# A change to a kernel

A Trainium2 kernel in Tile. Each change is traced through the code before it is run; then its result is given, and at the end why.

## The inputs

From the reference program:

~~~python
D_MODEL = 1024
BATCH = 1
SEQ = 512
DEPTH = 1
MEM_LEN = 256
FOX_HEADS = 8
FOX_HEAD_DIM = 64
DSA_HEADS = 8
DSA_HEAD_DIM = 64
IDX_HEADS = 8
IDX_DIM = 64
MEM_HEADS = 4
MEM_HEAD_DIM = 128
BRANCH_WIDTH = 512
N_BRANCHES = 3
D_FF = 2816
ROPE_THETA = 10000.0
Q_BLOCK = 128
TOPK_MAX = 256
EPS = 1e-6
SPLIT_SIZES = (
    BRANCH_WIDTH, BRANCH_WIDTH, BRANCH_WIDTH,
    FOX_HEADS,
    BRANCH_WIDTH, DSA_HEAD_DIM, DSA_HEAD_DIM,
    IDX_HEADS * IDX_DIM, IDX_DIM, IDX_HEADS,
    BRANCH_WIDTH,
    N_BRANCHES * D_MODEL,
)
SPLIT_POINTS = tuple(int(v) for v in np.cumsum(SPLIT_SIZES)[:-1])
D_IN = int(sum(SPLIT_SIZES))
D_MIX = D_MODEL
C_CONV = D_MIX // 2
C_POOL = D_MIX - C_CONV
CONV_HEADS = 8
CONV_WIDTH = 31
POOL_WINDOWS = (2, 4, 8, 16)
N_POOL_GROUPS = len(POOL_WINDOWS)
POOL_GROUP = C_POOL // N_POOL_GROUPS
D_IN_2 = 2 * C_CONV + C_POOL
D_FF_2 = ((8 * D_MODEL // 3 + 255) // 256) * 256
RMS_EPS = 1e-6
LN_EPS = 1e-5
_drawn_inputs = setup_inputs
def setup_inputs(seed=0):
    out = dict(first_inputs(seed))
    for name, value in second_inputs(seed + 1).items():
        if name != "x":
            out[name + "_2"] = value
    return out
def setup_inputs(seed=0):
    import zlib
    import numpy as np
    out = dict(_drawn_inputs(seed))
    spreads = {}
    factors = {'ffn1_norm': 4.72,
     'mix_norm': 4.511,
     'mem_norm': 8.0,
     'fox_q_norm': 8.0,
     'fox_k_norm': 8.0,
     'dsa_q_norm': 8.0,
     'dsa_k_norm': 8.0,
     'mem_q_norm': 8.0,
     'mem_k_norm': 8.0,
     'ffn2_norm': 6.614,
     'b_in_2': 38.186,
     'b_dw_2': 20.163,
     'ln_g_2': 84.683,
     'ln_b_2': 200.0,
     'g_mix_2': 8.0,
     's_pool_2': 8.0,
     'g_ffn_2': 8.0}
    for name, (base, spread) in spreads.items():
        noise = np.random.default_rng([zlib.crc32(name.encode()), seed]).standard_normal(out[name].shape)
        drawn = base * np.exp(spread * noise) if base else spread * noise
        out[name] = __import__('jax').numpy.asarray(drawn.astype(out[name].dtype))
    for name, factor in factors.items():
        out[name] = (out[name] * factor).astype(out[name].dtype)
    return out
~~~

## The kernel

This version passes the check below. Parts that the changes do not touch are left out, as marked.

~~~python
import heapq
from contextlib import ExitStack
import numpy as np
import concourse.bass as bass
import concourse.tile as tile
from concourse import mybir
from concourse._compat import with_exitstack
F32 = mybir.dt.float32
F32R = mybir.dt.float32r
BF = mybir.dt.bfloat16
I32 = mybir.dt.int32
AF = mybir.ActivationFunctionType
ALU = mybir.AluOpType
AX = mybir.AxisListType
P = 128
S = 512
NT = S // P
D = 1024
KB = D // P
FF = 2816
MEM = 256
EPS = 1e-6
LN_EPS = 1e-5
NEG = -1e30
FILL = -3.0e38
TAKEN = -3.3e38
KSEL = 128
CW = 31
RAW = 2
N_PE = 8
N_POOL = 7
DEPTH = 4
ORDER2 = (5, 0, 4, 1, 2, 3)
PM = 8000
SLACK = {'v': -600, 'p': 400, 'a': 200}
LO2 = 3
LO3 = None
BEH = 1
LND = 1500
FD = 1600
E2 = 900
E1 = 2000
YL = 0
LNS = 1000
LOM = None
TOPK = 1900
EX = 4
XA = 6000
XE = 800
XI = 2600
XS = 5000
XR = 0.3
WARM = 1
# ... lines 54 to 59 stand in the diff
AY = (400, 850)
CHUNKS = (8, 8, 6)
O_FQ, O_FK, O_FV, O_FF, O_DQ, O_DK, O_IQ, O_IK, O_MQ, O_G = (
    0, 512, 1024, 1536, 1544, 2056, 2184, 2696, 2768, 3280)
class Later:
    def __init__(self):
        self.now = 0.0
        self.queue = []
        self.n = 0
        self.free = {"v": 0.0, "p": 0.0, "a": 0.0}
        self.beside = []
        self.told = 0.0
        self.extra = 0.0
    def __call__(self, delay, fn, *a):
        self.n += 1
        heapq.heappush(self.queue, (self.now + delay, self.n, fn, a))
    def spend(self, eng, out, rate):
        n = 1
        for k in out.shape[1:]:
            n *= k
        self.free[eng] = max(self.free[eng], self.now) + 60 + rate * n
    def before(self, c):
        self.advance(c + self.told)
        self.told += c
    def advance(self, c):
        c = c or 0
        told = min(self.told, c)
        self.told -= told
        end = self.now + c - told
        while True:
            step = min(end, self.now + 200)
            while self.queue and self.queue[0][0] <= step:
                t, _, fn, a = heapq.heappop(self.queue)
                self.now = max(self.now, t)
                fn(*a)
            self.now = max(self.now, step)
            end, self.extra = end + self.extra, 0.0
            for b in list(self.beside):
                while all(self.free[e] <= self.now - SLACK[e] for e in b[0]):
                    r = next(b[1], self)
                    if r is self:
                        self.beside.remove(b)
                    if r is self or r:
# ... lines 103 to 114 left out
    def work(self, c):
        self.extra += c
    def every(self, period, g):
        def go():
            if next(g, self) is not self:
                self(period, go)
        self(0, go)
    def settle(self):
        while self.queue:
            _, _, fn, a = heapq.heappop(self.queue)
            fn(*a)
later = Later()
class Parts:
    def __init__(self, tiles):
        self.tiles = tiles
# ... lines 130 to 132 left out
def drain(g):
    for c in g:
        later.advance(c)
# ... lines 136 to 140 left out
def weave(main, fill, ratio):
    owed = 0.0
    for c in main:
        later.advance(c)
        owed += ratio * c
        while owed > 0 and fill is not None:
            t = next(fill, None)
            if t is None:
# ... lines 149 to 154 left out
    if fill is not None:
        drain(fill)
# ... lines 157 to 160 left out
def block_pair(ctx: ExitStack, tc: tile.TileContext, I, out, dbg=None):
# ... lines 162 to 164 left out
    consts = ctx.enter_context(tc.tile_pool(name="consts", bufs=1))
    wpool = ctx.enter_context(tc.tile_pool(name="wpool", bufs=3))
    small = ctx.enter_context(tc.tile_pool(name="small", bufs=2))
    psum = ctx.enter_context(tc.tile_pool(name="psum", bufs=1, space=bass.MemoryType.PSUM))
# ... lines 169 to 180 left out
    def bank(i, dtype=F32):
        return psum.tile([P, 512], dtype, name=f"bk{i}", tag=f"b{i}", bufs=1)
# ... lines 183 to 187 left out
    def act(o, i, f=AF.Copy, **k):
        nc.scalar.activation(o, i, f, **k)
        later.spend("a", o, 0.9)
    def tt(o, a, b, op, eng=None):
        (eng or nc.vector).tensor_tensor(out=o, in0=a, in1=b, op=op)
        later.spend("p" if eng else "v", o, 2.3 if eng else 1.06)
    def stt(o, a, s, b, op0, op1):
        later.spend("v", o, 1.17)
        nc.vector.scalar_tensor_tensor(o, a, s, b, op0=op0, op1=op1)
    def f(x):
        return x.bitcast(F32)
# ... lines 199 to 259 left out
            t = wpool.tile([P, 4, 256], F32, name="raw", tag="raw", bufs=RAW)
# ... lines 261 to 269 left out
    def w_prep(i):
        t, nk, c = raws.pop(i)
        hi = wpool.tile([P, 4, 256], F32R, name="whi", tag="whi", bufs=3)
        lo = wpool.tile([P, 4, 256], F32R, name="wlo", tag="wlo", bufs=3)
        if c == 512:
            hi = hi.rearrange("p (a b) c -> p a (b c)", b=2)
            lo = lo.rearrange("p (a b) c -> p a (b c)", b=2)
        act(hi[:, :nk, :c], t[:, :nk, :c])
        eng = nc.gpsimd if lo_eng[0] and i % lo_eng[0] == 0 else None
        tt(lo[:, :nk, :c], t[:, :nk, :c], f(hi)[:, :nk, :c], ALU.subtract, eng)
        parts[i] = (hi, lo)
# ... lines 281 to 297 left out
    ident = consts.tile([P, P], F32, name="ident")
    with tc.high_priority():
        nc.vector.tensor_scalar(ident, io, 0.0, None, op0=ALU.is_equal)
# ... lines 301 to 313 left out
    def rstd(o, s, n, eps, k):
        ms = small.tile([P, 32], F32, name="ms")
        nc.vector.tensor_scalar(ms[:, :k], s, 1.0 / n, eps, op0=ALU.mult, op1=ALU.add)
# ... lines 317 to 366 left out
    mb = [bank(k) for k in range(4)]
    mb = [mb[k % 4][:, k // 4 * MEM:(k // 4 + 1) * MEM] for k in range(KB)]
    for t in range(2):
        for k in range(KB):
            nc.tensor.transpose(mb[k][:, t * P:(t + 1) * P], memt[:, t, k * P:(k + 1) * P], ident)
        if t == 0:
            bk = bank(7)
            nc.tensor.transpose(bk[:, :16], rows0, ident[:16, :16])
# ... lines 375 to 380 left out
    for k in range(KB):
        act(mH[:, k], mb[k], scale=col("mem_norm", k))
        stt(mL[:, k], mb[k], col("mem_norm", k), f(mH)[:, k], ALU.mult, ALU.subtract)
# ... lines 384 to 401 left out
    def x_transpose():
        for k in range(KB):
            b = bank(k % 4)
            for t in range(NT):
                nc.tensor.transpose(b[:, t * P:(t + 1) * P], xt[:, t, k * P:(k + 1) * P], ident)
            def evac(k=k, b=b):
                act(aH[:, k], b, scale=col("ffn1_norm", k))
                nc.vector.tensor_copy(h[:, k], b)
                def lo():
                    stt(aL[:, k], h[:, k], col("ffn1_norm", k), f(aH)[:, k], ALU.mult, ALU.subtract)
                later(700, lo)
# ... lines 413 to 415 left out
    def tok_tile(name, bufs=1):
        return tok_pool[0].tile([P, NT, 256], F32, name=name, tag=name, bufs=bufs)
    def dense_tok(nk, lhs, ntok, ncol, banks, evac):
        nh = nk // 2
        bs = [bank(banks[i % len(banks)]) for i in range(ntok // 2)]
        for s in range(2):
            hi, lo = w_next()
            for t in range(ntok):
                o = bs[t // 2][:, (t % 2) * 256:(t % 2) * 256 + ncol]
                ts = slice(t * P, (t + 1) * P)
                for kk in range(nh):
                    k = s * nh + kk
                    mm(o, lhs[0][:, k, ts], hi[:, kk, :ncol], k == 0 and t % 2 == 0, False)
                    mm(o, lhs[0][:, k, ts], lo[:, kk, :ncol], False, False)
                    mm(o, lhs[1][:, k, ts], hi[:, kk, :ncol], False, k == nk - 1)
                if s and t % 2 == 1 and evac:
                    evac(t // 2, bs[t // 2].rearrange("p (t c) -> p t c", t=2))
                yield nh * 3 * 109
        return bs
    def norm_stages(xs, sqt, y, nt, nh, hd):
        n = nt * nh
        w = slice(0, nh * hd)
        rs = small.tile([P, 32], F32, name="rs")
        def a():
            act(sqt[:, :nt, w], xs[:, :nt, w], AF.Square)
        def b():
            ss = small.tile([P, 32], F32, name="ss")
            nc.vector.tensor_reduce(out=ss[:, :n].rearrange("p (t n) -> p t n", t=nt),
                                    in_=sqt[:, :nt, w].rearrange("p t (n d) -> p t n d", d=hd),
                                    op=ALU.add, axis=AX.X)
            rstd(rs[:, :n], ss[:, :n], hd, EPS, n)
        def c():
            rs3 = rs[:, :n].rearrange("p (t n) -> p t n", t=nt)
            tt(y[:, :nt, w].rearrange("p t (n d) -> p t n d", d=hd),
               xs[:, :nt, w].rearrange("p t (n d) -> p t n d", d=hd),
               rs3[:, :, :, None].to_broadcast([P, nt, nh, hd]), ALU.mult)
        return a, b, c
    def to_T(src, dst, nt, bk_i, eng, gain=None):
        b = bank(bk_i)
        later.work(107 * nt)
        for t in range(nt):
            nc.tensor.transpose(b[:, t * P:(t + 1) * P], src[t] if isinstance(src, list) else src[:, t], ident)
        if eng == "act":
            act(dst, b[:, :nt * P], scale=1.0 if gain is None else gain)
        elif gain is None:
# ... lines 461 to 492 stand in the diff
    def mem_kv():
        for c in range(4):
            xs = tok_tile("xs", 2) if c < 2 else None
            def ev(i, b, c=c, xs=xs):
                for t in range(2):
                    dst = xs[:, t] if c < 2 else vm[:, t, (c - 2) * 256:(c - 1) * 256]
                    act(dst, b[:, t], scale=mrt[:, t:t + 1])
            g = dense_tok(KB, (mH, mL), 2, 256, [4 + c % 2], ev)
            yield from g
            if c < 2:
                y = tok_tile("y", 2)
                na, nb, nn = norm_stages(xs, tok_tile("t"), y, 2, 2, 128)
                later(0, na)
                later(2000, nb)
                later(5000, nn)
                def fin(c=c, y=y):
                    for j in range(2):
                        to_T(y[:, :2, j * P:(j + 1) * P], kmT[:, 2 * c + j], 2, 6 + j, "act")
                later(8000, fin)
    gpair = pp.tile([P, 2, P], F32, name="gpair")
    gcols = consts.tile([P, 2], F32, name="gcols")
    gfx, gmx = gcols[:, 0:1], gcols[:, 1:2]
    def const_cols():
        b = bank(6)
        nc.tensor.transpose(b[:, :60], rows1, ident[:60, :60])
        nc.tensor.transpose(b[:, P:P + 4 * CW], rows2, ident[:4 * CW, :4 * CW])
        nc.vector.tensor_copy(cols, b[:, :60])
        nc.vector.tensor_copy(wd, b[:, P:P + 4 * CW])
    def gain_pairs():
        for e in range(2):
            stt(gpair[:, 0, e * 64:(e + 1) * 64], g_fq, 0.125, g_fk, ALU.mult, ALU.mult)
        stt(gpair[:, 1], g_mq, 128.0 ** -0.5, g_mk, ALU.mult, ALU.mult)
    def gain_cols():
        b = bank(7)
        for e in range(2):
            nc.tensor.transpose(b[:, e * P:(e + 1) * P], gpair[:, e], ident)
            nc.vector.tensor_copy(gcols[:, e:e + 1], b[:, e * P:e * P + 1])
    for t in range(NT):
        later(XS + XI * t, x_square, t)
# ... lines 532 to 539 left out
    act(identr, ident)
    identb = consts.tile([P, P], BF, name="identb")
    nc.vector.tensor_copy(identb, ident)
# ... lines 543 to 554 left out
    def rope_tables():
        with tc.tile_pool(name="rt", bufs=1) as rp:
# ... lines 557 to 566 left out
            nc.vector.tensor_scalar(n, n, MAGIC, None, op0=ALU.add)
            nc.vector.tensor_scalar(n, n, MAGIC, None, op0=ALU.subtract)
            for c in (C1, C2, C3, C4):
                stt(ang, n, -c, ang, ALU.mult, ALU.add)
# ... lines 571 to 573 left out
            stt(n, ang, -1.0, ang, ALU.mult, ALU.max)
            nc.vector.tensor_scalar(n, n, -1.0, float(np.pi / 2), op0=ALU.mult, op1=ALU.add)
# ... lines 576 to 578 left out
    def dense_T(nk, rhs, outs, evac=None, stop=True):
        n = min(4, nk) if nk != 6 else 3
        for s in range(nk // n):
            hi, lo = w_next()
            last = (s + 1) * n == nk
            groups = [range(n)] if not last or n <= 2 else [range(n - 2), range(n - 2, n)]
            for g in groups:
                for m in range(2):
                    for kk in g:
                        k = s * n + kk
                        cs = slice(m * P, (m + 1) * P)
                        mm(outs[m], hi[:, kk, cs], rhs[0][:, k], k == 0, False)
                        mm(outs[m], hi[:, kk, cs], rhs[1][:, k], False, False)
                        last_mm[0] = mm(outs[m], lo[:, kk, cs], rhs[0][:, k], False, k == nk - 1 and stop)
# ... lines 593 to 599 left out
    def stats_a():
        b = bank(6)
# ... lines 602 to 604 left out
    def bcast_r(b):
        for t in range(NT):
            mm(b[:, t * P:(t + 1) * P], rt[:, t:t + 1].to_broadcast([P, P]), ident, True, True)
    def stats_b():
        b = bank(7)
        bcast_r(b)
        act(R, b)
    def h_add(m, b, scale, gain):
        stt(h[:, m], b, scale, h[:, m], ALU.mult, ALU.add)
        if gain is None:
            return
        act(aH[:, m], h[:, m], scale=col(gain, m))
        if m == 0:
            act(acc, h[:, m], AF.Square)
        else:
            sq = scratch[0]()
            act(sq, h[:, m], AF.Square)
            tt(acc, acc, sq, ALU.add, nc.gpsimd)
        stt(aL[:, m], h[:, m], col(gain, m), f(aH)[:, m], ALU.mult, ALU.subtract)
# ... lines 624 to 629 left out
    def rot(n=6):
        bi[0] = (bi[0] + 1) % n
        return bank(bi[0])
    def ffn(first, scale, gain, down=None, beside=None):
        with tc.tile_pool(name="ffn", bufs=2, reuse_waits="tile") as fp:
            b0 = 0
            scratch[0] = lambda: fp.tile([P, S], F32, name="t", tag="t", bufs=2)
            for ci, n in enumerate(CHUNKS):
                hH = fp.tile([P, 8, S], F32R, name="hH", bufs=1)
                hL = fp.tile([P, 8, S], F32R, name="hL", bufs=1)
                for j in range(0, n, 2):
                    G = [rot(), rot()]
                    drain(dense_T(KB, (aH, aL), G))
# ... lines 643 to 658 left out
                    drain(g)
                    for m in range(2):
# ... lines 661 to 663 left out
                        tt(hL[:, j + m], t, f(hH)[:, j + m], ALU.subtract)
# ... lines 665 to 669 left out
                else:
                    for c in range(4):
                        o = [rot(), rot()]
                        drain(dense_T(n, (hH, hL), o,
                                      lambda m, b: h_add(2 * c + m, b, scale, gain if lastc else None)))
# ... lines 675 to 679 left out
    with tc.tile_pool(name="mix", bufs=1, reuse_waits="tile") as mp:
# ... lines 681 to 685 left out
        four = [P, 4, S]
        rest = [dram.tile([P, KB // 2, S], F32, name=f"rest{i}") for i in range(2)]
        for r, t in zip(rest, h.tiles):
            nc.gpsimd.dma_start(r, t)
        h.tiles = None
        xd = mp.tile([P, NT, 208], F32, name="xd")
        h1 = consts.tile(four, F32R, name="h1k", tag="h1")
        dkS = h1[:, 0:2]
        fkL = [h1[:, 2:4], mp.tile([P, 2, S], F32R, name="fkL")]
        ikS = slot("D", [P, 2, S], F32R, "ikS")
        iqS = [slot("A", four, F32R, "iq0"), slot("E", four, F32R, "iq1")]
        work = [mp.tile([P, (t + 1) * P], F32, name=f"work{t}") for t in range(NT)]
        cosq = mp.tile([P, NT, 2, 32], F32, name="cosq")
        sinq = mp.tile([P, NT, 2, 32], F32, name="sinq")
        cosi = cosd[:, :, None, :].to_broadcast([P, NT, 2, 32])
        def ev_tok(dst):
            def ev(i, b):
                for t in range(2):
                    d = dst(2 * i + t)
                    act(d, b[:, t, :d.shape[-1]], scale=rt[:, 2 * i + t:2 * i + t + 1])
            return ev
        def rope_sin(y, tmp, nh, sn):
            y4 = y[:, :, :nh * 64].rearrange("p t (n e d) -> p t n e d", e=2, d=32)
            t4 = tmp[:, :, :nh * 64].rearrange("p t (n e d) -> p t n e d", e=2, d=32)
            for e in range(2):
                tt(t4[:, :, :, e], y4[:, :, :, 1 - e],
                   sn[:, :, e][:, :, None, :].to_broadcast([P, y.shape[1], nh, 32]), ALU.mult, nc.gpsimd)
        def rope_cos(y, o, nh, cs=None, hs=slice(0, NT)):
            n = y.shape[1]
            if cs is None:
                tt(o[:, :, :nh * 64].rearrange("p t (m d) -> p t m d", d=32),
                   y[:, :, :nh * 64].rearrange("p t (m d) -> p t m d", d=32),
                   cosd[:, hs][:, :, None, :].to_broadcast([P, n, nh * 2, 32]), ALU.mult)
            else:
                tt(o[:, :, :nh * 64].rearrange("p t (n d) -> p t n d", d=64),
                   y[:, :, :nh * 64].rearrange("p t (n d) -> p t n d", d=64),
                   cs.rearrange("p t e d -> p t (e d)")[:, :, None, :].to_broadcast([P, n, nh, 64]), ALU.mult)
        ready = {}
        def want(n, *cs):
# ... lines 725 to 731 stand in the diff
                hs = slice(2 * i, 2 * i + 2)
                x2 = xs[:, hs]
                def y2():
                    if i not in y:
                        y[i] = mp.tile([P, 2, 256], F32, name="y", tag="yh", bufs=YB)
                    return y[i]
                def tmp():
                    return mp.tile([P, 2, 256], F32, name="t2", tag="t2", bufs=T2)
                if norm:
                    fns = []
                    def na():
                        fns.extend(norm_stages(x2, tmp(), y2(), 2, nh, hd))
                        fns[0]()
                    later(600, na)
                    later(2400, lambda: fns[1]())
                    later(5600, lambda: fns[2]())
                    src, d = y2, 6600
                else:
                    src, d = lambda: x2, 1000
                if roped:
                    tm = []
                    q = roped == "q"
                    def ra():
                        tm.append(tmp())
                        rope_sin(src(), tm[0], 4, (sinq if q else sind)[:, hs])
                    def rb():
                        rope_cos(src(), y2(), 4, cosq[:, hs] if q else None, hs)
                    def rc():
                        tt(y2(), y2(), tm[0], ALU.add)
                    later(d, ra)
                    later(d + (1500 if q else 0), rb)
                    later(d + 2400, rc)
                    d += 3400
                return d
            dl = {}
            def ev(i, b):
                ev_tok(lambda t: xs[:, t])(i, b)
                dl["d"] = half(i)
            def fin(j=0):
# ... lines 771 to 788 stand in the diff
        def group_d():
            bs = yield from dense_tok(KB, (aH, aL), NT, 208, (0, 1), None)
            stats_a()
            def ev():
                for i in range(2):
                    ev_tok(lambda t: xd[:, t])(i, bs[i].rearrange("p (t c) -> p t c", t=2))
            later(3000, ev)
            later(3500, stats_b)
            later(5000, d1)
            later(6500, d2)
            later(9500, d3)
            later(11500, d4)
            later(17000, d5)
        sm8 = lambda n: small.tile([P, NT, 8], F32, name=n, bufs=1)
        lf = sm8("lf")
        def d1():
            d["tm"] = mp.tile([P, NT, 64], F32, name="dsq", tag="p", bufs=4)
            act(d["tm"], xd[:, :, 0:64], AF.Square)
            gh = g_dq.rearrange("p (e d) -> p e d", e=2)
            for e in range(2):
                ge = gh[:, e][:, None, :].to_broadcast([P, NT, 32])
                go = gh[:, 1 - e][:, None, :].to_broadcast([P, NT, 32])
                stt(cosq[:, :, e], cosd, 0.125, ge, ALU.mult, ALU.mult)
                stt(sinq[:, :, e], sind[:, :, e], 0.125, go, ALU.mult, ALU.mult)
            nc.vector.tensor_scalar(iw, xd[:, :, 192:200], float(8 ** -0.5 * 64 ** -0.5), None, op0=ALU.mult)
            d["fz"] = sm8("fz")
            tt(d["fz"], xd[:, :, 200:208], bf[:, None, :].to_broadcast([P, NT, 8]), ALU.add)
            na = sm8("na")
            stt(na, d["fz"], -1.0, d["fz"], ALU.mult, ALU.min)
            d["ee"] = sm8("ee")
            act(d["ee"], na, AF.Exp)
        def d2():
            d["y"] = mp.tile([P, NT, P], F32, name="dy", tag="p", bufs=4)
            ss = small.tile([P, 32], F32, name="ss")
            nc.vector.tensor_reduce(out=ss[:, :NT], in_=d["tm"], op=ALU.add, axis=AX.X)
            d["rs"] = small.tile([P, 32], F32, name="rs")
            rstd(d["rs"][:, :NT], ss[:, :NT], 64, EPS, NT)
            nc.vector.tensor_copy(d["y"][:, :, 64:128], xd[:, :, 128:192])
            ee = d["ee"]
            uu = sm8("uu")
            nc.vector.tensor_scalar(uu, ee, 1.0, None, op0=ALU.add)
            d["ll"] = sm8("ll")
            act(d["ll"], uu, AF.Ln)
            dd = d["dd"] = sm8("dd")
            nc.vector.tensor_scalar(dd, uu, 1.0, None, op0=ALU.subtract)
            tt(dd, ee, dd, ALU.subtract)
            ru = sm8("ru")
            nc.vector.reciprocal(ru, uu)
            tt(dd, dd, ru, ALU.mult)
        def d3():
            tt(d["ll"], d["ll"], d["dd"], ALU.add)
            nc.vector.tensor_scalar(lf, d["fz"], 0.0, None, op0=ALU.min)
            tt(lf, lf, d["ll"], ALU.subtract)
            y = d["y"]
            tt(y[:, :, :64], xd[:, :, 0:64], d["rs"][:, :NT, None].to_broadcast([P, NT, 64]), ALU.mult)
            tt(y[:, :, :64], y[:, :, :64], g_dk[:, None, :].to_broadcast([P, NT, 64]), ALU.mult)
            d["z"] = mp.tile([P, NT, P], F32, name="dz", tag="p", bufs=4)
            rope_sin(y, d["z"], 2, sind)
        def d4():
            y = d["y"]
            rope_cos(y, y, 2)
            tt(y, y, d["z"], ALU.add)
            d["zz"] = mp.tile([P, 2, NT, P], F32, name="dzz", tag="PT")
            z2 = y.rearrange("p t (n d) -> p t n d", d=64)
            for e in range(2):
                nc.vector.tensor_copy(d["zz"][:, e].rearrange("p t (r d) -> p t r d", d=64),
                                      z2[:, :, e:e + 1].to_broadcast([P, NT, 2, 64]))
        def keys_split(src, dst, bk_i):
            b = bank(bk_i)
            for t in range(NT):
                nc.tensor.transpose(b[:, t * P:(t + 1) * P], src[:, t], ident)
            act(dst[:, 0], b)
            tt(dst[:, 1], b, f(dst)[:, 0], ALU.subtract)
        def d5():
            keys_split(d["zz"][:, 0], dkS, 4)
            keys_split(d["zz"][:, 1], ikS, 5)
            b = bank(7)
            for t in range(NT):
                for s in range(t + 1):
                    mm(b[:, t * 8:(t + 1) * 8], tri if s == t else ones, lf[:, s], s == 0, s == t)
            nc.vector.tensor_copy(c_t, b[:, :32].rearrange("p (t n) -> p t n", t=NT))
        drain(group_d())
        drain(proj_tok("iq", iqS, 0, None, "i", norm=False, banks=(2, 3)))
        drain(proj_tok("iq", iqS, 1, None, "i", norm=False, banks=(0, 1)))
        V = slot("B", [P, NT, 512], F32, "V")
        mqT = slot("C", four, F32, "mqT")
        def fox_v():
            for c in range(2):
                yield from dense_tok(KB, (aH, aL), NT, 256, (0, 1),
                                     ev_tok(lambda t: V[:, t, c * 256:(c + 1) * 256]))
        def mem_q():
            for c in range(2):
                yield from proj_tok("mq", mqT, c, gmx, None, nh=2, hd=128)
        def idx_units():
            for t in range(NT):
                n = (t + 1) * P
                for hd in range(8):
                    b = bank(2 + hd % 2)
                    stack_mm(b[:, :n], iqS[hd // 4][:, hd % 4], hd % 2, ikS[:, 0], ikS[:, 1], slice(t * P, n), n)
                    rl = mp.tile([P, S], F32, name="rl", tag="p", bufs=4)
                    act(rl[:, :n], b[:, :n], AF.Relu)
                    if hd == 0:
                        nc.vector.tensor_scalar(work[t], rl[:, :n], iw[:, t, 0:1], None, op0=ALU.mult)
                    else:
                        stt(work[t], rl[:, :n], iw[:, t, hd:hd + 1], work[t], ALU.mult, ALU.add)
                    yield n * 0.84
                if t:
                    d = work[t][:, t * P:]
                    nc.gpsimd.affine_select(d, d, pattern=[[-1, P]], compare_op=ALU.is_ge, fill=FILL, base=0,
                                            channel_multiplier=1)
        def topk():
            for i in range(KSEL // 8):
                m8 = [small.tile([P, 8], F32, name=f"m8{t}") for t in range(NT)]
                for t in range(1, NT):
                    nc.vector.max(m8[t], work[t])
                    yield
                for t in range(1, NT):
                    nc.vector.match_replace(out=work[t], in_to_replace=m8[t], in_values=work[t], imm_value=TAKEN)
                    yield
            for t in range(1, NT):
                nc.vector.tensor_scalar(work[t], work[t], TAKEN, NEG, op0=ALU.not_equal, op1=ALU.mult)
                yield
            nc.vector.tensor_scalar(work[0], io, 0.0, NEG, op0=ALU.is_gt, op1=ALU.mult)
# ... lines 912 to 917 left out
        def attention(*kinds):
# ... lines 919 to 921 left out
            def s0(i):
                (nkeys, qk, mx, _), hd, t = units[i]
                n = nkeys(t)
                b = bank(2 + i % 2)
                qk(hd, t, b[:, :n])
                nm = small.tile([P, 1], F32, name="nm", bufs=4)
                if mx is None:
                    nc.vector.tensor_reduce(out=nm, in_=b[:, :n], op=ALU.max, axis=AX.X, negate=True)
                    live[i] = (b, nm)
                else:
                    pt = mp.tile([P, S], F32, name="pe", tag="p", bufs=4)
                    nc.vector.tensor_tensor_reduce(out=pt[:, :n], in0=b[:, :n], in1=mx[t], op0=ALU.add, op1=ALU.min,
                                                   scale=-1.0, scalar=3.0e38, accum_out=nm)
                    live[i] = (pt, nm)
            def s1(i):
                (nkeys, _, mx, _), hd, t = units[i]
# ... lines 938 to 941 left out
                act(pt[:, :n], b[:, :n], AF.Exp, bias=nm, scale=-1.0 if mx else 1.0, accum_out=l)
# ... lines 943 to 949 left out
            def s3(i):
                (nkeys, *_), hd, t = units[i]
                pt, l = live[i]
                nk = nkeys(t) // P
                b = bank(4)
                for k in range(nk):
                    nc.tensor.transpose(b[:, k * P:(k + 1) * P], pt[:, k * P:(k + 1) * P], ident)
                live[i] = b
            def s4(i):
                (nkeys, *_), hd, t = units[i]
# ... lines 960 to 965 left out
            for i in range(N + DEPTH + 1):
# ... lines 967 to 969 left out
                if i - DEPTH >= 1 and units[i - DEPTH - 1][2] == NT - 1:
                    (*_, pv), hd, _ = units[i - DEPTH - 1]
# ... lines 972 to 981 left out
        def split_out(pair, b, oH, oL):
            act(oH[:, pair], b)
            tt(oL[:, pair], b, f(oH)[:, pair], ALU.subtract)
        obank = {}
        def causal_pv(val, fin):
            def pv(hd, PT):
                pair, s = divmod(hd, 2)
                if s == 0:
                    obank[pair] = bank(6 + pair % 2)
# ... lines 991 to 993 left out
                if s == 1:
                    fin(pair, b)
# ... lines 996 to 1000 left out
        def mem_pv(hd, PT):
            b = bank(6 + hd % 2)
# ... lines 1003 to 1007 left out
        def two_banks():
            if fill_banks[0]:
                return [bank(i) for i in fill_banks[0]]
            return [rot(4), rot(4)]
        def gate_cols(z):
            for c in range(2):
                def ev(m, b):
                    tt(z[:, 2 * c + m], b, R, ALU.mult)
                    act(z[:, 2 * c + m], z[:, 2 * c + m], AF.Tanh, scale=0.5)
                yield from dense_T(KB, (aH, aL), two_banks(), ev)
        def branch_cols(z, half, first, oH, oL, done=None):
            for c in range(2):
                def ev(m, b):
                    j = 2 * c + m
                    if first:
                        stt(merged[half][:, j], z[:, j], 1.0, b, ALU.add, ALU.mult)
                    else:
                        stt(z[:, j], z[:, j], 1.0, b, ALU.add, ALU.mult)
                        tt(merged[half][:, j], merged[half][:, j], z[:, j], ALU.add, nc.gpsimd)
# ... lines 1027 to 1034 left out
        weave(attention((range(4), lambda t: MEM, mem_qk_mm, None, mem_pv)), g, RATIO0)
        kvx.__exit__(None, None, None)
        fill_banks[0] = None
        kvx2 = tc.tile_pool(name="kv2", bufs=1, side="right", reuse_waits="tile")
        kp2 = kvx2.__enter__()
        aq = kp2.tile([P, 2, 2, S], F32R, name="aq")
        def fox_aug():
            tar = mp.tile([P, NT, 2, 2, P], F32R, name="tar", tag="PT")
            flat = tar.rearrange("p a b c d -> p (a b c d)")
            z = mp.tile([P, S], F32, name="zero", tag="p", bufs=4)
            nc.gpsimd.memset(z, 0.0)
            for i in range(4):
                act(flat[:, i * S:(i + 1) * S], z)
            v = tar.rearrange("p t q s (n r) -> p t q s n r", r=32)
            c4 = c_t.rearrange("p t (s n) -> p t s n", s=2)
            one = ones[:, :32].rearrange("p (t s n) -> p t s n", t=NT, s=2)
            nl = small.tile([P, NT, 8], F32, name="nl")
            nc.vector.tensor_scalar(nl, c_t, -1.0, None, op0=ALU.mult)
            n4 = nl.rearrange("p t (s n) -> p t s n", s=2)
            for s in range(2):
                for q, src in ((0, c4), (1, n4)):
                    o = 0 if q == 0 else 2
                    act(v[:, :, q, s, :, o], src[:, :, s])
                    tt(v[:, :, q, s, :, o + 1], src[:, :, s], f(v[:, :, q, s, :, o]), ALU.subtract)
                    for e in range(2):
                        act(v[:, :, q, s, :, 2 - o + e], one[:, :, s])
            def fin():
                for q in range(2):
                    for s in range(2):
                        b = bank(6 + s, F32R)
                        for t in range(NT):
                            nc.tensor.transpose(b[:, t * P:(t + 1) * P], tar[:, t, q, s], identr)
                        act(aq[:, q, s], f(b))
                ready["aq", 0] = True
            later(12000, fin)
        later(0, fox_aug)
        resting = [dram.tile(four, F32, name=f"sum{i}") for i in range(2)]
        for half in range(2):
            drain(branch_cols(zc[half], half, True, ocH, ocL))
            nc.gpsimd.dma_start(resting[half], merged[half])
# ... lines 1075 to 1082 stand in the diff
        def fox_qk_mm(hd, t, o):
            n = (t + 1) * P
            qs = slice(t * P, n)
            a0 = 32 * (hd % 4)
            if hd == 4 and t == 0:
                restore(0)
            stack_mm(o, fqS[hd // 4][:, hd % 4], hd % 2, fkS[hd // 4][:, hd % 4],
                     fkL[hd // 4][:, hd % 4 // 2], qs, n, False)
            mm(o, aq[a0:a0 + 4, 0, hd // 4, qs], aq[a0:a0 + 4, 1, hd // 4, :n], False, False)
            mm(o[:, t * P:], identb, cmaskb, False, True)
        dqS = [slot("I", four, F32R, "dq0"), consts.tile(four, F32R, name="dq1", tag="h0")]
        oaF = slot("D", four, F32, "oaF")
        za = slot("E", four, F32, "za")
        def dsa_q():
            for c in range(2):
                yield from proj_tok("dq", dqS, c, None, "q")
        causal = lambda t: (t + 1) * P
        fill_banks[0] = (0, 1)
        oa = []
        def fox_out(pair, b):
            act(oaF[:, pair], b)
            if pair == 3:
                oa.append(slot("B", four, F32R, "oaH"))
                oa.append(slot("F", four, F32R, "oaL"))
                for j in range(4):
                    act(oa[0][:, j], oaF[:, j])
                    tt(oa[1][:, j], oaF[:, j], f(oa[0])[:, j], ALU.subtract)
        def branch_a():
            yield from dsa_q()
            yield from gate_cols(za)
            while not oa:
                yield 0
            yield from branch_cols(za, 0, False, *oa)
            z = slot("E", four, F32, "za2")
            yield from gate_cols(z)
            yield from branch_cols(z, 1, False, *oa)
        def dsa_qk_mm(hd, t, o):
            n = (t + 1) * P
            if hd == 0 and t == 0:
                want("dq", 0, 1)
                drain(background)
                restore(1)
            stack_mm(o, dqS[hd // 4][:, hd % 4], hd % 2, dkS[:, 0], dkS[:, 1], slice(t * P, n), n)
# ... lines 1126 to 1133 left out
        want("fq", 0, 1)
        want("fk", 0, 1)
        want("aq", 0)
        weave(attention((range(8), causal, fox_qk_mm, None,
                         causal_pv(lambda hd, k: V[:, k, hd * 64:(hd + 1) * 64], fox_out)),
                        (range(8), causal, dsa_qk_mm, work,
# ... lines 1140 to 1143 left out
        h.tiles = h_tiles()
# ... lines 1145 to 1148 left out
        def mg_split(half, j):
# ... lines 1150 to 1153 left out
            tt(mgL[half][:, j], merged[half][:, j], f(mgH[half])[:, j], ALU.subtract)
        for half in range(2):
            z = slot("E", four, F32, "zb") if half == 0 else mp.tile(four, F32, name="zb1", tag="PT")
            drain(gate_cols(z))
            drain(branch_cols(z, half, False, obH, obL, mg_split))
        later.settle()
        for c in range(4):
            drain(dense_T(KB, (Parts(mgH), Parts(mgL)), [rot(), rot()],
# ... lines 1162 to 1173 left out
    tt(wdl, wd, f(wdh), ALU.subtract)
    def diagonals():
        n = 0
        for tap in T_PE:
            for j in range(4):
                c = tap * 4 + j
                act(dgH[:, tap, j], ident, scale=f(wdh)[:, c:c + 1])
                act(dgL[:, tap, j], ident, scale=wdl[:, c:c + 1])
# ... lines 1182 to 1187 left out
    drain(dg)
    section(4)
    PADU, PADP = 32, 16
    with tc.tile_pool(name="b2", bufs=1, reuse_waits="tile") as bp:
# ... lines 1192 to 1203 left out
        tt(wpL, wp, f(wpH), ALU.subtract)
# ... lines 1205 to 1207 left out
        for j, w in enumerate((2, 4, 8, 16)):
# ... lines 1209 to 1221 left out
        def u_ev(j, o):
# ... lines 1223 to 1228 left out
            def e1():
                stt(u[:, j, PADU:], tb, col("b_in_2", j), sg, ALU.add, ALU.mult)
                act(hl[:, 0], u[:, j])
                later(E2, e2)
            def e2():
                tt(hl[:, 1], u[:, j], f(hl[:, 0]), ALU.subtract)
                uhl[j] = hl
            later(E1, e1)
        begun, done = set(), set()
        nc0 = acc
        def ln_shift():
            later.work(1708)
            b = bank(4)
# ... lines 1242 to 1244 left out
            act(nc0, b, scale=1.0 / 256)
            done.add("c")
        def conv_pe(j):
            later.work(N_PE * 3 * 216)
            b = bank(4 + j % 2)
            uH, uL = uhl[j][:, 0], uhl[j][:, 1]
            for i, tap in enumerate(T_PE):
# ... lines 1252 to 1256 left out
            begun.add(j)
        def conv_pool():
            for j in range(4):
                while j not in uhl:
                    yield True
                for i, tap in enumerate(T_POOL):
                    if i == 0:
                        pc = bp.tile([P, S], F32, name="pc", tag="pc", bufs=1)
                        act(pc, win(u, j, tap), scale=wcol(tap, j))
                    else:
                        pr = bp.tile([P, S], F32, name="pr", tag="pr", bufs=2)
                        act(pr, win(u, j, tap), scale=wcol(tap, j))
                        tt(pc, pc, pr, ALU.add, nc.gpsimd)
# ... lines 1270 to 1272 left out
                tt(pa[:, j], pa[:, j], pc, ALU.add, nc.gpsimd)
                yield
                if j >= 2:
                    while "c" not in done:
                        yield True
                    tt(pa[:, j], pa[:, j], nc0, ALU.subtract, nc.gpsimd)
                done.add(("p", j))
                yield
                if j == 2:
                    for i in range(2):
                        tt(v[:, i], v[:, i], nc0, ALU.subtract, nc.gpsimd)
                        act(u[:, i, PADU:], v[:, i], AF.Square)
                        done.add(("q", i))
                        yield
        def conv_dve():
            for j in range(4):
                while j not in uhl:
                    yield True
                b = [bank(6), bank(7)]
                for i, tap in enumerate(T_DVE):
# ... lines 1293 to 1295 left out
                    else:
                        stt(b[i % 2], win(u, j, tap), wcol(tap, j), b[i % 2], ALU.mult, ALU.add)
# ... lines 1298 to 1300 left out
                for i in range(2):
                    tt(v[:, j], b[i], v[:, j], ALU.add)
                    yield
                done.add(("v", j))
        def steps(g, n):
            for _ in range(n):
# ... lines 1307 to 1314 left out
        ys, pooled = {}, set()
        def pool_mean(j):
# ... lines 1317 to 1319 left out
            while sh < w:
                nx = bp.tile([P, PADP + S], F32, name="pw", tag="pw", bufs=2)
                lo = 2 * sh - 1
                tt(nx[:, lo:], cur[:, lo:], cur[:, lo - sh:PADP + S - sh], ALU.add, nc.gpsimd)
                cur = nx
                sh *= 2
            def fin():
                y = tmp()
                ct = bp.tile([P, 16], F32, name="ct", tag="ct", bufs=2)
                stt(y, cur[:, PADP:], 1.0 / w, pz[:, j, PADP:], ALU.mult, ALU.subtract)
                tt(ct, cur[:, PADP:PADP + 16], icnt[:, j], ALU.mult)
                tt(y[:, :16], ct, pz[:, j, PADP:PADP + 16], ALU.subtract)
# ... lines 1332 to 1334 left out
                def lo():
                    tt(yL, y, f(yH), ALU.subtract)
                    ys[j] = yH, yL
                    later(PM, pool_mm, j)
                later(YL, lo)
            later(later.free["p"] - later.now + FD, fin)
        def pool_mm(j):
            later.work(3 * 216)
            yH, yL = ys[j]
            b = bank(4 + j % 2)
# ... lines 1345 to 1347 left out
            pooled.add(j)
            act(yp[0][:, j], b, scale=col("s_pool_2", j))
            stt(yp[1][:, j], b, col("s_pool_2", j), f(yp[0])[:, j], ALU.mult, ALU.subtract)
# ... lines 1351 to 1363 left out
        for i, j in enumerate(ORDER2):
            o1 = [rot4(), rot4()]
            g = dense_T(KB, (aH, aL), o1)
            if i == 0:
                drain(g)
# ... lines 1369 to 1375 left out
            drain(g)
# ... lines 1377 to 1384 left out
        dm, b5 = bank(4), bank(5)
        def col_sums(o, src, first, last):
            later.work(856)
            with behind():
              for t in range(NT):
                mm(b5[:, o + t:o + t + 1], src[:, t * P:(t + 1) * P], ones[:, 0:1], first and t == 0, last)
        def ln_2():
# ... lines 1392 to 1395 left out
            later.work(854)
# ... lines 1397 to 1400 left out
        def ln_3():
            act(u[:, 3, PADU:], v[:, 3], AF.Square)
            col_sums(8, v[:, 3], False, True)
            later.work(854)
# ... lines 1405 to 1409 left out
            stt(e[:, 4:8], e[:, 0:4], -512.0, e[:, 0:4], ALU.mult, ALU.mult)
            tt(e[:, 8:12], b5[:, 0:4], e[:, 4:8], ALU.add)
            rstd(rt, e[:, 8:12], 512, LN_EPS, NT)
            ln_out()
        def ln_out():
            ts = []
            def a0(j):
                stt(v[:, j], dm, -1.0 / 512, v[:, j], ALU.mult, ALU.add)
            def a1(j):
                tt(v[:, j], v[:, j], b, ALU.mult)
                ts.append(tmp())
                act(ts[j], v[:, j], AF.Silu, scale=col("ln_g_2", j), bias=col("ln_b_2", j))
            def a2(j):
                act(yc[0][:, j], ts[j])
                tt(yc[1][:, j], ts[j], f(yc[0])[:, j], ALU.subtract)
                done.add(("y", j))
            a0(0)
            a0(1)
            later.work(856)
            b = bank(6)
# ... lines 1430 to 1439 left out
        for c in (2, 3):
            drain(dense_T(4, yp, [rot4(), rot4()], lambda m, b: h_add(2 * c + m, b, 1.0, None)))
        kept = [rot4() for _ in range(4)]
        for c in range(2):
            drain(dense_T(4, yp, kept[2 * c:2 * c + 2], stop=False))
        while ("y", 3) not in done:
            later.advance(500)
        for a in range(2):
            o = [bank(4 + i) for i in range(4)] if a else kept
            for s in range(2):
                hi, lo = w_next()
                for m in range(4):
                    cs = slice(m * P, (m + 1) * P)
                    for kk in range(2):
# ... lines 1454 to 1456 left out
                        mm(o[m], lo[:, kk, cs], yc[0][:, k], False, k == 3)
# ... lines 1458 to 1463 left out
    with tc.tile_pool(name="last", bufs=1, side="right", reuse_waits="tile") as lp:
# ... lines 1465 to 1468 left out
        def to_tok():
            stats_b()
            for k in range(KB):
                b = bank(6 + k % 2)
                for t in range(NT):
                    nc.tensor.transpose(b[:, t * P:(t + 1) * P], h[:, k, t * P:(t + 1) * P], ident)
                act(hr[:, :, k * P:(k + 1) * P], b.rearrange("p (t c) -> p t c", t=NT))
        def down(ci, n, hH, hL, lastc):
            if not lastc:
                for c in range(4):
                    def ev(i, b):
                        d = hr[:, 2 * i:2 * i + 2, c * 256:(c + 1) * 256]
                        tt(d, b, d, ALU.add)
                    drain(dense_tok(n, (hH, hL), NT, 256, next_banks(), ev))
# ... lines 1483 to 1486 left out
            for c in range(4):
                hi, lo = w_next()
                for t in range(NT):
                    if c % 2 == 0:
                        bs[t, c // 2] = bank(order[(c // 2) * 4 + t])
                    o = bs[t, c // 2][:, (c % 2) * 256:(c % 2 + 1) * 256]
                    ts = slice(t * P, (t + 1) * P)
                    for k in range(n0):
                        mm(o, hH[:, k, ts], hi[:, k], k == 0 and c % 2 == 0, False)
                        mm(o, hH[:, k, ts], lo[:, k], False, False)
# ... lines 1497 to 1499 left out
            for t in range(NT):
                ts = slice(t * P, (t + 1) * P)
# ... lines 1502 to 1504 left out
                for a in range(2):
                    hi, lo = ws[a]
                    o = bs[t, a]
                    for k in range(2):
                        mm(o, hH[:, n0 + k, ts], hi[:, k], False, False)
                        mm(o, hH[:, n0 + k, ts], lo[:, k], False, False)
                        mm(o, hL[:, n0 + k, ts], hi[:, k], False, k == 1)
                    d = hr[:, t, a * 512:(a + 1) * 512]
                    tt(d, o, d, ALU.add)
# ... lines 1514 to 1516 left out
                tt(fss[:, 0:1], fss[:, 0:1], fss[:, 1:2], ALU.add)
                rstd(frt, fss[:, 0:1], D, EPS, 1)
                def fin(t=t, fs=fs, frt=frt):
                    for a in range(2):
                        cs = slice(a * 512, (a + 1) * 512)
                        stt(fs[:, cs], hr[:, t, cs], frt, gf[:, cs], ALU.mult, ALU.mult)
                        nc.sync.dma_start(out[0, t * P:(t + 1) * P, cs], fs[:, cs])
                pend = [fin]
# ... lines 1525 to 1534 left out
def kernel(**inputs):
# ... lines 1536 to 1548 left out
    for i, (shape, dtype) in enumerate(_OUTS):
# ... lines 1550 to 1556 left out
~~~

## The check

Each version is built for the chip and then run in the instruction-level simulator with its race detector on. The run must end, and the outputs must be finite and agree with the reference within bounds. A version can fail by a data race, a semaphore race, a deadlock, NaN or inf, wrong values, a read of memory that it has not written, or a refusal by the build. The simulator fills memory that was never written with NaN and refuses most reads of bytes that still belong to an earlier tile. Tile gives a tile its slot at its first write; tiles of one tag take their slots in the order in which the code first writes them, while other ready work may be reordered; a deadlock over slots is found when the kernel is built.

## Change 1, to the kernel above

~~~diff
--- before.py
+++ after.py
@@ -54,6 +54,9 @@
 MAN = ('vap', '-', 'v', '-', 'vp', '-')
 YB = 2
 FA = 10000
+SL = 800
+TJ = 1300
+TD = 2000
 RATIO0 = 1.5
 T2 = 2
 RATIO = 0.95
@@ -461,32 +464,24 @@
             nc.vector.tensor_copy(dst, b[:, :nt * P])
         else:
             nc.vector.tensor_scalar(dst, b[:, :nt * P], gain, None, op0=ALU.mult)
-    def to_stack(src, dst, bk_i, gain=None):
+    def to_stack(src, dst, bk_i, gain=None, lo=None):
         b = bank(bk_i)
         later.work(107 * NT)
         for t in range(NT):
             nc.tensor.transpose(b[:, t * P:(t + 1) * P], src[t], ident)
-        for e in range(2):
-            r, q = slice(64 * e, 64 * e + 64), slice(64 - 64 * e, 128 - 64 * e)
-            if gain is None:
-                act(dst[e][r], b[r])
-                tt(dst[e][q], b[r], f(dst[e])[r], ALU.subtract)
-            else:
-                act(dst[e][r], b[r], scale=gain[r])
-                stt(dst[e][q], b[r], gain[r], f(dst[e])[r], ALU.mult, ALU.subtract)
-    def to_dup(src, dst, lo, bk_i):
-        b = bank(bk_i)
-        later.work(107 * NT)
-        for t in range(NT):
-            nc.tensor.transpose(b[:, t * P:(t + 1) * P], src[t], ident)
-        for e in range(2):
-            r, q = slice(64 * e, 64 * e + 64), slice(64 - 64 * e, 128 - 64 * e)
-            act(dst[e][r], b[r])
-            tt(lo[r], b[r], f(dst[e])[r], ALU.subtract)
-            DUP[0](dst[e][q], dst[e][r])
-    def dup_pool(o, i):
-        nc.gpsimd.tensor_copy(o, f(i))
-    DUP = [dup_pool]
+        rs = [(slice(64 * e, 64 * e + 64), slice(64 - 64 * e, 128 - 64 * e)) for e in range(2)]
+        for e, (r, _) in enumerate(rs):
+            act(dst[e][r], b[r], scale=1.0 if gain is None else gain[r])
+        def low():
+            for e, (r, q) in enumerate(rs):
+                o = dst[e][q] if lo is None else lo[r]
+                if gain is None:
+                    tt(o, b[r], f(dst[e])[r], ALU.subtract)
+                else:
+                    stt(o, b[r], gain[r], f(dst[e])[r], ALU.mult, ALU.subtract)
+                if lo is not None:
+                    nc.gpsimd.tensor_copy(dst[e][q], f(dst[e])[r])
+        later(SL, low)
     def stack_mm(o, q, e, k, lo, ts, n, stop=True):
         mm(o, q[:, ts], k[:, :n], True, False)
         mm(o, q[64 * e:64 * e + 64, ts], lo[64 * e:64 * e + 64, :n], False, stop)
@@ -725,7 +720,7 @@
             if not all((n, c) in ready for c in cs):
                 print("early", n)
                 later.settle()
-        def proj_tok(name, dstT, c, gain, roped, nh=4, hd=64, norm=True, banks=(0, 1), los=None):
+        def proj_tok(name, dstT, c, gain, roped, nh=4, hd=64, norm=True, banks=(0, 1), los=None, bks=(5, 5)):
             xs = tok_tile("xs")
             y = {}
             def half(i):
@@ -771,18 +766,15 @@
                 if isinstance(dstT, list):
                     src = [y[t // 2][:, t % 2, j * P:(j + 1) * P] for t in range(NT)]
                     dst = [dstT[c][:, 2 * j + i] for i in range(2)]
-                    if los:
-                        to_dup(src, dst, los[c][:, j], 5)
-                    else:
-                        to_stack(src, dst, 5, gain)
+                    to_stack(src, dst, bks[j], gain, los and los[c][:, j])
                 else:
                     to_T([y[t // 2][:, t % 2, j * P:(j + 1) * P] for t in range(NT)], dstT[:, 2 * c + j], NT, 5, "act" if j else "dve", gain)
                 if j == 0:
-                    later(1300, fin, 1)
+                    later(TJ, fin, 1)
                 else:
-                    ready[name, c] = True
+                    later(SL + 1, ready.setdefault, (name, c), True)
             yield from dense_tok(KB, (aH, aL), NT, 256, banks, ev)
-            later(dl["d"] + 2000, fin)
+            later(dl["d"] + TD, fin)
         c_t = mp.tile([P, NT, 8], F32, name="c_t")
         iw = mp.tile([P, NT, 8], F32, name="iw")
         d = {}
@@ -1075,8 +1067,8 @@
         fqS = [slot("G", four, F32R, "fq0"), slot("F", four, F32R, "fq1")]
         fkS = [slot("A", four, F32R, "fk0"), slot("C", four, F32R, "fk1")]
         for c in range(2):
-            drain(proj_tok("fq", fqS, c, gfx, None))
-            drain(proj_tok("fk", fkS, c, None, None, los=fkL))
+            drain(proj_tok("fq", fqS, c, gfx, None, bks=(4, 5)))
+            drain(proj_tok("fk", fkS, c, None, None, los=fkL, bks=(4, 5)))
         def restore(half):
             merged[half] = slot("AC"[half], four, F32, f"mg{half}")
             nc.gpsimd.dma_start(merged[half], resting[half])
~~~

### Trace

1. Hunks in order:
   - Constants: `SL = 800`, `TJ = 1300`, `TD = 2000` are added.
   - `to_stack`: gains `lo=None`. It issues both `act` writes at once and pushes `low()` by `later(SL, low)`. `to_dup`, `dup_pool` and `DUP` go. Touched: one PSUM bank, `dst[e]` halves, `fkL`.
   - `proj_tok`: gains `bks=(5, 5)`.
   - `fin`: one call to `to_stack` with `bks[j]`. The delays 1300 and 2000 become `TJ` and `TD` with equal values. `ready[name, c]` is now set through `later(SL + 1, ready.setdefault, (name, c), True)`.
   - The fq/fk loop passes `bks=(4, 5)`, so bank 4 is new there.

2. Names and calls. `later.__call__(delay, fn, *a)` stores `a = ((name, c), True)`, and the pop runs `fn(*a)`, which is `ready.setdefault((name, c), True)`. The stored key is the tuple that `want` looks up by `(n, c) in ready`. `low` closes over `b`, `dst`, `gain`, `lo` and `rs`, all locals of one call, so a later call cannot rebind them; its loop variables are its own. `los and los[c][:, j]` gives None for `los=None` and otherwise a [128, 512] view of `fkL[c]`, which is [P, 2, S]. No printed line outside the removed block names `DUP` or `to_dup`; the omitted lines cannot be checked.

3. Operands. For e=0, `r` is 0:64 and `q` 64:128; for e=1 they swap.
   - Without `lo`: `act` writes `dst[0][0:64]` and `dst[1][64:128]`; `low` writes `dst[0][64:128]` and `dst[1][0:64]`. All four halves are covered.
   - With `lo`: `tt` writes `lo[0:64]` then `lo[64:128]`, and GpSimd copies `dst[e][r]` into `dst[e][q]`, SBUF to SBUF. The PSUM input `b` goes only to ScalarE and VectorE, which fits the Trainium skill's PSUM page: GpSimd cannot touch PSUM, and a VectorE instruction may take at most one PSUM tensor input. Here the other tensor, `f(dst[e])[r]`, is SBUF.
   - `scale=1.0` with no gain is the identity. With a gain, `gain[r]`, `b[r]` and `dst[e][r]` share a start partition.
   - Values: low part = b·gain − rounded high, as before.

4. Neighbours in one `to_stack`. Both acts now precede both subtractions. `low` for e=0 reads `dst[0][r]`, written by the first act; writing `dst[0][q]` touches other partitions. Could ScalarE on `b[64:128]` meet VectorE on `b[0:64]` in one bank? These are dependencies on one tile's bank, and Tile serializes same-bank accesses of two engines within a tensor. No hand-written wait was in the removed block.

5. Could a consumer be traced before `low`? Take fin(0) at time T: `low0` is queued at T+800, `fin(1)` at T+1300. fin(1) queues `low1` at T+2100 and `ready` at T+2101. The heap sorts by time and then count, so `ready` follows both lows. `want("fq", 0, 1)`, `want("fk", 0, 1)` and `want("dq", 0, 1)` are printed ahead of their readers. If a key is missing, `later.settle()` runs.

6. `settle` does not move `now`. With stale now = N, popping fin(0) pushes `low0` at N+800 and `fin(1)` at N+1300; fin(1) then pushes `low1` at N+800 and `ready` at N+801. `low0` pops before fin(1), `low1` before `ready`, and the loop runs until the queue is empty. Thus both lows are traced before `want` returns. For iq and mq, the waits lie in omitted lines, so their order cannot be shown; for iq the key is now set after the low half.

7. Bank 4 for fq/fk. Loop trips: fq0, fk0, fq1, fk1, each with `dense_tok` of 8 yields of 4·3·109 = 1308, so 10464. Each norm projection has d = 6600, so fin(0) comes 8600 after its drain. Consecutive fin(0) are therefore at least about 10464 apart, while one projection's bank use ends at fin(0)+2100. First trip: bank 4 at T, its low at T+800, bank 5 at T+1300, its low at T+2100. Middle and last trips are the same shifted. Dense outputs sit in banks 0 and 1, `fox_aug`'s `fin` in 6 and 7. Fox attention's `s3` takes bank 4 after the `want` calls, by which time the lows are traced.

8. Same bank twice: dq and iq use (5, 5). fin(1) at T+1300 takes a new bank-5 tile after `low0` at T+800, so each tile is read fully before the next is written in code order.

9. Can another user of bank 5 come between? `group_d` queues `d5` at t0+17000. iq0's drain ends near t0+10464; `half` returns 1000+3400 = 4400; fin(0) is near t0+10464+4400+2000 = 16864. Its `low0` is then near 17664, after `d5`. So `keys_split(d["zz"][:, 1], ikS, 5)` may be traced with a newer bank-5 tile while the old tile still has a read to come. Does this cycle or overwrite?

10. Tracing that case: old tile A gets transposes and acts; new tile B's first write, by `keys_split`, needs A's release, and a release depends on all of A's accessors, `low0` included. So B cannot overwrite A. `low0` needs only A and the act results, and writes `iqS` halves; it reads nothing of B, `ikS` or `c_t`. On VectorE, `d5`'s blocked subtraction is not ready, while `low0` is ready and may be placed ahead. First writes keep the order A, B. No arrow runs from B back to `low0`, so no cycle follows. fin(1) at about 18164 then takes a third tile after both.

11. `y` tiles (`yh`, `YB` = 2) are read last by the transposes, still inside `fin` at unchanged delays, so their release point is not later. `dst` slots such as A and E hold their tiles through `low`; the fk tile that reuses A comes far later. No new SBUF allocation appears.

12. Weighing: no certain fault was found. The riskiest new access is `low0`'s read of bank 5 after `d5` may have claimed the bank; it is closed by the release that depends on every accessor and by `low0` needing nothing from `d5`. What stays open is omitted waits for iq and any omitted use of `DUP`. The forecast is that the version passes.

Verdict before the run: it passes the check (chance of passing: 80 in 100).

### Result

The version deadlocked.

~~~text
DeadlockException: Deadlock detected!
Tile bk5_3421 (needed by I-3422, InstMatmult from kernel.py::851) is waiting for a slot of tag 'b5' of pool 'psum' (bufs=1); all of that tag's slots are held by bk5_3407.
Tile h1_7659 (needed by I-7661, InstDMACopy from kernel.py::1138) is waiting for a slot of tag 'h1' (without tag= or offset=, a tile's tag is its name) of pool 'consts' (bufs=1); all of that tag's slots are held by h1k_3019.
Tile raw_3510 (needed by I-3511, InstDMACopy from kernel.py::269) is waiting for a slot of tag 'raw' (without tag= or offset=, a tile's tag is its name) of pool 'wpool' (bufs=2); all of that tag's slots are held by raw_3333, raw_3393.
If the tiles on a line above must be live at the same time, raise bufs= for their tag or give some of them another tag.
  line 1544, in kernel: with _tile.TileContext(nc) as tc:
~~~

## Trying a fix

The first line names `bk5_3421`, wanted by I-3422 (line 851), and its holder `bk5_3407`. Counting back fits step 9: `fin(0)` of iq takes 3407 and traces four transposes and two acts; `d5` then takes bank 4 (3414), four transposes, act and subtraction, and reaches 3421. `low`, deferred by `later(SL, low)`, is traced after that, although the release of 3407 needs its read. The first queue time is near 16864, `d5` is at 17000, `low` near 17664. The build did not let `low` pass the blocked work. The `raw` and `h1` lines are likely consequences. The second `keys_split` needs a bank with no read still to be traced. Bank 6, last used by `stats_a`, supplies it whatever the delays. The printed fq, fk and dq calls show no such crossing.

~~~diff
--- before.py
+++ after.py
@@ -854,5 +854,5 @@
         def d5():
             keys_split(d["zz"][:, 0], dkS, 4)
-            keys_split(d["zz"][:, 1], ikS, 5)
+            keys_split(d["zz"][:, 1], ikS, 6)
             b = bank(7)
             for t in range(NT):
~~~

With `ikS` split through bank 6, `d5` never asks for bank 5 while iq still owes its low half; the next bank-5 tile is that of `fin(1)`, 500 after `low`. `keys_split` reads its own tile at once, so it leaves nothing pending in bank 6. PSUM totals stay the same. The risks are an unprinted holder of bank 6, or a second crossing of a deferred low half in left-out lines; both look small. Chance of passing: 84 in 100.

The patched version passed the check.

The run confirms that moving the `ikS` split to bank 6 removes the deadlock and that no second fault that the check finds hid behind it; the patched version was not run on a chip. The patch removes the crossing on tag `b5`; the postponed low half stays. "Bank 6, last used by `stats_a`" guesses in part at left-out lines. The printed lines show no second place to mend.

## Why change 1 failed

The rule that decides the case: with a one-slot tag, the last read of a tile must not be kept, as by a fixed engine order, behind work that waits for the first write of the next tile of that tag. It comes from `bufs=1` in `bank`, from the message, and from the passing run, in which `d5` no longer claims that tag. The message does not name the edge that kept `low` from going ahead; VectorE's order, with `keys_split`'s `tt(dst[:, 1], ...)` ahead of `low`, is likely. In the passing kernel `to_stack` issued `act` and subtraction in the same call, so nothing could come between.

On a chip. The build stops while the instructions are being ordered, so no program exists and nothing reaches a chip.

The trace in hindsight. Step 9 found the place and its times. Its sums hold on the printed lines (8 × 1308 = 10464, plus 4400 and 2000).

Step 10 went wrong at "`low0` is ready and may be placed ahead" and "No arrow runs from B back to `low0`". It counted only data edges as able to close a cycle. It saw `keys_split`'s subtraction on VectorE, issued before `low`'s and blocked behind the transposes, and set that order aside. With `bufs=1` in `bank`, a read kept by VectorE's order behind the work that waits for the next claim was reason enough to expect a deadlock.

Step 8 holds among `proj_tok` calls but does not reach `d5`. Step 12 repeated step 10's closure.

To carry over. When a change postpones the last read of a tile from a one-slot tag, list every other callback that claims that tag within the delay. If one can be issued first, and the order of the read's engine is fixed so that the read stays behind work waiting for that claim, count it as a slot deadlock and do not rely on the scheduler moving the read ahead.
